# A change to a kernel

A Trainium2 kernel in raw Bass. Each change is traced through the code before it is run; then its result is given, and at the end why.

## The inputs

From the reference program:

~~~python
D_MODEL = 2048
BATCH = 1
SEQ = 256
DEPTH = 1
Q_BLOCK = 128
ROPE_THETA = 10000.0
NORM_EPS = 1e-6
MLA_HEADS = 8
MLA_NOPE_DIM = 128
MLA_ROPE_DIM = 64
MLA_V_DIM = 128
MLA_Q_LORA = 512
MLA_KV_LORA = 256
MLA_OUT = MLA_HEADS * MLA_V_DIM
DIFF_HEADS = 4
DIFF_HEAD_DIM = 128
DIFF_V_DIM = 2 * DIFF_HEAD_DIM
DIFF_W = DIFF_HEADS * 2 * DIFF_HEAD_DIM
DIFF_OUT = DIFF_HEADS * DIFF_V_DIM
MIX_WIDTH = MLA_OUT + DIFF_OUT
IN_SPLITS = (MLA_Q_LORA, MLA_KV_LORA, MLA_ROPE_DIM, DIFF_W, DIFF_W, DIFF_W)
IN_WIDTH = sum(IN_SPLITS)
MEM_TOKENS = 256
X_HEADS = 4
X_HEAD_DIM = 128
X_WIDTH = X_HEADS * X_HEAD_DIM
FFN_HIDDEN = int(math.ceil(8 * D_MODEL / 3 / 256) * 256)
PLE_DIM = 256
HEAD_DIM = 128
ATTN_HEADS = 8
RET_HEADS = 8
ATTN_WIDTH = ATTN_HEADS * HEAD_DIM
RET_WIDTH = RET_HEADS * HEAD_DIM
MIX_WIDTH_2 = ATTN_WIDTH + RET_WIDTH
IN_COLS = 3 * ATTN_WIDTH + 4 * RET_WIDTH
D_FF = -(-(8 * D_MODEL) // (3 * 256)) * 256
MOBA_BLOCK = 256
MOBA_TOPK = 3
MOBA_Q_CHUNK = 32
def setup_inputs(seed=0):
    out = dict(first_inputs(seed))
    for name, value in second_inputs(seed + 1).items():
        if name != "x":
            out[name + "_2"] = value
    return out
def setup_inputs(seed=0):
    import zlib
    import numpy as np
    out = dict(_drawn_inputs(seed))
    spreads = {}
    factors = {'g_q_lat': 8.0,
     'g_kv_lat': 8.0,
     'g_diff_sub': 3.783,
     'g_xattn': 8.0,
     'g_mem': 8.0,
     'g_ffn': 3.384,
     'q_norm_2': 8.0,
     'k_norm_2': 8.0,
     'g_ret_2': 2.997,
     'g_ple_2': 22.25,
     'b_ple_gate_2': 200.0}
    for name, (base, spread) in spreads.items():
        noise = np.random.default_rng([zlib.crc32(name.encode()), seed]).standard_normal(out[name].shape)
        drawn = base * np.exp(spread * noise) if base else spread * noise
        out[name] = __import__('jax').numpy.asarray(drawn.astype(out[name].dtype))
    for name, factor in factors.items():
        out[name] = (out[name] * factor).astype(out[name].dtype)
    return out
~~~

## The kernel

This version passes the check below. Parts that the changes do not touch are left out, as marked.

~~~python
from contextlib import ExitStack, contextmanager
import numpy as np
import concourse.bass as bass
from concourse import mybir
F32 = mybir.dt.float32
F32R = mybir.dt.float32r
I32 = mybir.dt.int32
ALU = mybir.AluOpType
ACT = mybir.ActivationFunctionType
AX = mybir.AxisListType
P = 128
T = 256
TT = T // P
D = 2048
KC = D // P
CB = 4
NB = CB * P
UK = 2
UE = UK * NB
RING = 4
MLA_H, NOPE, ROPE, Q_LAT, KV_LAT = 8, 128, 64, 512, 256
DIFF_H = 4
# ... lines 23 to 26 left out
GROUPS = (4, 4, 3)
# ... lines 28 to 32 left out
BCOLS = CB * T
# ... lines 34 to 53 left out
U_RES = D // NB * (KC // UK)
U_XO = D // NB * (CB // UK)
U_MLP = 2 * sum(GROUPS) * (KC // UK) + sum(D // NB * g * CB // UK for g in GROUPS)
U_IN2 = 14 * (KC // UK)
U_PLE = D // NB * (PLE // P // UK)
# ... lines 59 to 65 stand in the diff
    def __init__(self):
        self.fixed, self.per, self.turn = 0, 0, None
    def add(self, n=1):
        self.fixed += n
        return self.value()
# ... lines 71 to 75 left out
def turns(engine, n, counts):
# ... lines 77 to 81 left out
    for tally, per in counts.items():
        assert tally.fixed - start[tally] == per, (tally.fixed - start[tally], per)
        tally.fixed += (n - 1) * per
        tally.turn = None
FIRST_JOBS = [("diff", h) for h in range(DIFF_H)] + [("mla", h) for h in range(MLA_H)]
CROSS_JOBS = [("cross", h) for h in range(X_H)]
# ... lines 88 to 93 stand in the diff
KEPT = ("diff", "ret")
SPLIT = ("mla", "cross", "moba")
def outputs_at(n0, n_jobs, step):
    return [n for n in range(n0, n0 + n_jobs) if n - n0 + (1 if JOBS[n][0] == "ret" else 3) == step]
def two_blocks(nc: bass.Bass, stream, x_in, vectors, consts, tables, positions, out):
    with ExitStack() as ctx:
        def sb(name, shape, dt=F32):
            return ctx.enter_context(nc.sbuf_tensor(name, shape, dt))
        def sem(name):
            return ctx.enter_context(nc.semaphore(name))
# ... lines 104 to 107 left out
        norm_hi = sb("norm_hi", [P, KC * T], F32R)
        norm_lo = sb("norm_lo", [P, KC * T], F32R)
        mix_hi = sb("mix_hi", [P, KC * T], F32R)
        mix_lo = sb("mix_lo", [P, KC * T], F32R)
        heads = sb("heads", [P, 14 * BCOLS])
        tmp_a = sb("tmp_a", [P, BCOLS])
        tmp_b = sb("tmp_b", [P, BCOLS])
        tmp_c = sb("tmp_c", [P, BCOLS])
# ... lines 116 to 120 left out
        r_main = sb("r_main", [P, T + TT])
# ... lines 122 to 127 left out
        acc = ctx.enter_context(nc.psum_tensor("acc", [P, 2, BCOLS], F32))
        pt = ctx.enter_context(nc.psum_tensor("pt", [P, 2, 2 * T], F32))
        po = ctx.enter_context(nc.psum_tensor("po", [P, 2, 2 * T], F32))
        raw_landed = [sem(f"raw_landed{i}") for i in range(RING)]
# ... lines 132 to 137 left out
        raw_read = sem("raw_read")
        w_used = sem("w_used")
        block_taken = sem("block_taken")
        rows_ready = sem("rows_ready")
        squares_ready = sem("squares_ready")
        tile_squares = sem("tile_squares")
        sums_ready = sem("sums_ready")
# ... lines 145 to 148 left out
        hi_ready = sem("hi_ready")
# ... lines 150 to 153 left out
        heads_ready = sem("heads_ready")
        scores_done = sem("scores_done")
        nmax_ready = sem("nmax_ready")
        exp_ready = sem("exp_ready")
# ... lines 158 to 168 left out
        def chunks(t, first, n=CB):
            return t[:, first * T:(first + n) * T]
        def block_of(t, b):
            return t[:, bass.ds(b * BCOLS, BCOLS)]
# ... lines 173 to 184 left out
        DQ, DK, DV, QN, QR, KN, MV, KR = 0, 8, 16, 24, 32, 36, 44, 52
        XK, XV, XQ = 0, 4, 8
        AQ, AK, AV, RQ, RK, RV, RG = 0, 8, 16, 24, 32, 40, 48
        PP = 0
        NU = KC // UK
        NBD = D // NB
# ... lines 191 to 193 left out
        def _(sp):
            def load(r, slot):
                sp.dma_start(raw[:, slot, :], stream[bass.ds(r, 1)].rearrange("o p n -> (o p) n"))\
                    .then_inc(raw_landed[slot], 16)
            def load_x(b):
                sp.dma_start(block_of(x, b), block_of(x_in, b)).then_inc(x_landed[b], 16)
# ... lines 200 to 205 left out
            with sp.Fori(0, RAWS // RING - 1) as i:
                for s in range(RING):
                    sp.wait_ge(raw_read, i * RING + (s + 1))
                    load(i * RING + (RING + s), s)
            for r in range(RAWS // RING * RING, RAWS):
                sp.wait_ge(raw_read, r - RING + 1)
                load(r, r % RING)
            for b in range(NBD):
                sp.wait_ge(out_ready, b + 1)
                sp.dma_start(block_of(out, b), block_of(x, b)).then_inc(out_stored, 16)
            sp.wait_ge(out_stored, 16 * NBD)
        @block.gpsimd
        def _(pool):
# ... lines 219 to 221 left out
            pool.wait_ge(heads_ready, ROTATED_FIRST)
            pool.dma_start(tab[:, :], tables).then_inc(tab_landed, 16)
        @block.tensor
        def _(pe):
            units, blocks, operands, seen, tiles, means, rotated, spreads = (Tally() for _ in range(8))
            job = [0]
            norm, mix = (norm_hi, norm_lo), (mix_hi, mix_lo)
# ... lines 229 to 232 left out
            def one_block(n_units, act, k0=0, token_major=False, need=None, mid=None, mid_at=5):
# ... lines 234 to 236 left out
                slot = (blocks.fixed - 1) % 2
                if blocks.fixed > 2:
                    pe.wait_ge(block_taken, blocks.value(2))
                for ki in range(n_units):
                    units.add()
                    s = (units.fixed - 1) % RING
                    pe.wait_ge(raw_read, unit_split())
                    if need:
                        pe.wait_ge(*need(ki))
# ... lines 246 to 267 left out
            def released(n):
                if n >= 0:
                    kind = JOBS[n][0]
                    if kind in KEPT:
                        pe.wait_ge(kept_ready, nth(n, KEPT))
                    else:
                        pe.wait_ge(head_split, nth(n, SPLIT))
            def means_read():
                if means.fixed:
                    pe.wait_ge(ms_ready, means.fixed)
            def token_sums(src, n, ready=None, bank=0, both=False):
                if bank == 0:
                    means_read()
                released(job[0] - 1)
                released(job[0] - 2)
                if ready:
                    pe.wait_ge(*ready)
                for c in range(n):
                    last = pe.matmul(po[:, bank, 0:T], ones[:, :], src[:, c * T:(c + 1) * T],
                              start=c == 0, stop=c == n - 1, skip_group_check=True)
                for t in range(TT if both else 0):
                    for c in range(n):
                        last = pe.matmul(po[:, bank, T + t:T + t + 1], src[:, c * T + t * P:c * T + (t + 1) * P],
# ... lines 291 to 298 stand in the diff
                means_read()
                if job[0]:
                    pe.wait_ge(probsT_ready, nth(transposed[0], SOFT))
            def head_sums(src, per=1):
                pe.wait_ge(tile_squares, tiles.add())
                transposed_read()
                for h in range(4):
                    for t in range(TT):
                        for c in range(per):
                            at = (h * per + c) * T + t * P
                            last = pe.matmul(pt[:, 0, h * TT + t:h * TT + t + 1], src[:, at:at + P], ones[:, 0:1],
                                             start=h == 0 and t == 0 and c == 0, stop=c == per - 1,
                                             skip_group_check=True)
                last.then_inc(sums_done, 1)
                means.add()
            def spread():
                pe.wait_ge(inverse_ready, spreads.add())
                transposed_read()
                for h in range(4):
                    for t in range(TT):
                        at = h % 2 * T + t * P
# ... lines 320 to 334 left out
            def mlp(need):
                for g, n in enumerate(GROUPS):
# ... lines 337 to 343 left out
                    operands.add(n)
                    nd = n * CB // UK
                    with turns(pe, NBD // 2, {units: 2 * nd, blocks: 2}):
                        for _ in range(2):
# ... lines 348 to 354 stand in the diff
                    else:
                        pe.wait_ge(exp_ready, nth(n - 2, SOFT))
                if kind == "ret":
                    for kk in range(TT):
# ... lines 359 to 364 left out
                for comp in range(2 if kind == "diff" else 1):
                    parts = {"diff": [(DQ + 2 * h + comp, DK + 2 * h + comp)],
                             "mla": [(QN + h, KN + h), (QR + h // 2, KR + h % 2)],
                             "cross": [(XQ + h, XK + h)], "moba": [(AQ + h, AK + h)]}[kind]
                    for t in range(TT):
                        width = (t + 1) * P if kind == "moba" else T
                        for i, (q, k) in enumerate(parts):
                            at = (comp * TT + t) * T
# ... lines 373 to 377 left out
            def transposes(n):
# ... lines 379 to 381 left out
                pe.wait_ge(probs_ready, nth(n, SOFT))
                if n >= 2 and nth(n - 2, SOFT):
                    pe.wait_ge(probsT_ready, nth(n - 2, SOFT))
                means_read()
                prob = probs[n % 3]
# ... lines 387 to 392 left out
            def values(n):
                kind, h = JOBS[n]
                if kind == "ret":
                    pe.wait_ge(decayed_ready, nth(n, ("ret",)))
                else:
                    pe.wait_ge(probsT_ready, nth(n, SOFT))
# ... lines 399 to 401 left out
                first, width, wide = {"diff": (DV, 8 * P, 2), "mla": (MV, 8 * P, 1), "cross": (XV, 4 * P, 1),
                                      "ret": (RV, 8 * P, 1), "moba": (AV, 8 * P, 1)}[kind]
                for e in range(wide):
                    for kk in range(TT):
                        q0 = kk * P if kind in ("ret", "moba") else 0
                        v = first * T + kk * width + (h * wide + e) * P
                        last = pe.matmul(po[:, n % 2, e * T + q0:(e + 1) * T], heads[:, v:v + P],
                                         prob_t[:, kk * T + q0:(kk + 1) * T], start=kk == 0 and e == 0,
# ... lines 410 to 422 stand in the diff
                    if 2 <= i < n_jobs + 2:
# ... lines 424 to 429 stand in the diff
            one_block(NU, norm, mid=tile_sums(Q_LAT // P))
            one_block(NU, norm, mid=tile_sums(KV_LAT // P, True))
# ... lines 432 to 447 stand in the diff
            pe.wait_ge(head_split, MLA_H)
            residual(NU, mix)
            one_block(NU, norm, need=operand_need(operands.fixed), mid=added_sums())
            operands.add(NBD)
            attend(len(CROSS_JOBS))
            residual(CB // UK, mix, need=lambda ki: (head_split, MLA_H + UK * (ki + 1)))
            need = operand_need(operands.fixed)
# ... lines 455 to 460 left out
            operands.add(NBD)
            for b in range(1, 5):
                one_block(NU, norm, token_major=b == 4, mid={1: lambda: head_sums(tmp_b), 3: spread})
            one_block(NU, norm, token_major=True)
# ... lines 465 to 475 stand in the diff
            residual(NU, mix, peel=True)
# ... lines 477 to 484 stand in the diff
        def _(act):
            raws, units, taken, rows, means, nmaxs = (Tally() for _ in range(6))
            job = [0]
            def take_raw():
                raws.add()
                at = raws.fixed - 1
                turn = at // RING + 1
                if raws.turn is not None:
                    turn = raws.turn * (raws.per // RING) + turn
                act.wait_ge(raw_landed[at % RING], turn * 16)
                return raw[:, at % RING, :]
            def split(n):
                for _ in range(n):
                    if units.turn is None and units.fixed == UNITS:
                        return
                    src = take_raw()
                    units.add()
                    if units.fixed > RING:
                        act.wait_ge(w_used, units.value(RING))
                    act.activation(w_hi[:, (units.fixed - 1) % RING, :], src, ACT.Copy).then_inc(w_hi_ready, 1)
            def roots(r):
                act.wait_ge(ms_ready, means.add())
# ... lines 507 to 511 left out
            def wait_taken(n=1):
                act.wait_ge(block_taken, taken.add(n))
            def wait_rows():
                act.wait_ge(rows_ready, rows.add())
            def hi_gained(src, dst, b, name, n=CB):
                for c in range(n):
# ... lines 518 to 525 stand in the diff
                    last = act.activation(tmp_b[a + half:a + 2 * half, :], tmp_a[a:a + half, :], ACT.Copy)
                last.then_inc(swap_ready, 1)
            def residual_block(b, name):
                wait_taken()
                squares(block_of(x, b))
# ... lines 531 to 539 left out
            def mlp(last_gain):
                def pair(i, first=False):
# ... lines 542 to 546 left out
                    act.activation(tmp_b[:, :], tmp_a[:, :], ACT.Sigmoid).then_inc(func_ready, 1)
# ... lines 548 to 550 left out
                    act.activation(block_of(mix_hi, i), tmp_b[:, :], ACT.Copy).then_inc(hi_ready, 1)
                for g, n in enumerate(GROUPS):
# ... lines 553 to 564 left out
                    else:
                        for b in range(NBD):
# ... lines 567 to 572 left out
                            last.then_inc(squares_ready, 1)
                            hi_gained(block_of(x, b), norm_hi, b, "g_both")
            def exps(n):
                kind, h = JOBS[n]
                if kind == "ret":
                    return
                if n >= 3 and JOBS[n - 3][0] in SOFT:
                    act.wait_ge(trans_done, nth(n - 3, SOFT))
                act.wait_ge(nmax_ready, nth(n, SOFT))
# ... lines 582 to 588 stand in the diff
            def copy_transposed(n):
                kind, h = JOBS[n]
                if kind == "ret":
                    return
                act.wait_ge(trans_done, nth(n, SOFT))
                if n >= 2:
                    act.wait_ge(head_done, n - 1)
                dst = tmp_c[:, n % 2 * 2 * T:(n % 2 + 1) * 2 * T]
# ... lines 597 to 602 left out
            def keep(n):
                kind, h = JOBS[n]
                act.wait_ge(head_done, n + 1)
                if kind == "diff":
                    act.activation(chunks(heads, DQ + 2 * h, 2), po[:, n % 2, :], ACT.Copy).then_inc(kept_ready, 1)
                elif kind == "ret":
# ... lines 609 to 620 stand in the diff
                    if at and i in at:
                        at[i]()
                job[0] += n_jobs
            def head_squares(src, dst, kept):
                act.wait_ge(kept_ready, kept)
                act.activation(dst, src, ACT.Square).then_inc(tile_squares, 1)
            def wait_scaled():
                act.wait_ge(ms_ready, means.add())
            def head_hi(first, src, wait=wait_scaled):
                wait()
                act.activation(chunks(mix_hi, first, src.shape[1] // T), src, ACT.Copy).then_inc(kept_hi_ready, 1)
# ... lines 632 to 635 left out
            def start_squares(b):
                if b:
                    act.wait_ge(sums_ready, b)
# ... lines 639 to 648 left out
            act.activation(lam[:, 2:4], lam[:, 2:4], ACT.Exp).then_inc(func_ready, 1)
# ... lines 650 to 653 left out
            act.activation(tmp_c[:, :], tmp_a[:, :], ACT.Square).then_inc(tile_squares, 1)
# ... lines 655 to 662 left out
            act.activation(tmp_c[:, 0:2 * T], tmp_a[:, 0:2 * T], ACT.Square).then_inc(tile_squares, 1)
# ... lines 664 to 666 left out
            last.then_inc(hi_ready, 1)
            split_with_root(r_kv[:, :])
            wait_taken()
            swap(P // 2)
            for _ in range(3):
# ... lines 672 to 693 stand in the diff
            residual(NU, "g_xattn")
            split_with_root(r_main[:, 0:T])
            taken.add()
            attend(len(CROSS_JOBS))
# ... lines 698 to 704 left out
            act.activation(r_main[:, :], r_main[:, :], ACT.Sqrt).then_inc(root_ready, 1)
            split(2)
            for b in range(4):
                wait_taken()
                act.activation(tmp_b[:, :], tmp_a[:, :], ACT.Square).then_inc(tile_squares, 1)
# ... lines 710 to 714 left out
                split(4)
            taken.add(2)
            split(NU)
            with turns(act, 4, {units: NU, raws: NU, taken: 1}):
# ... lines 719 to 730 stand in the diff
                4: lambda: head_squares(chunks(heads, RQ), chunks(heads, RK), ret_kept),
                5: lambda: roots(r_head[:, :]),
# ... lines 733 to 745 stand in the diff
                else:
                    split(NU)
                wait_taken()
                for c in range(CB):
# ... lines 750 to 754 left out
        def _(dve):
            (raws, units, ends, taken, his, squared, added, sums, roots_n, swaps, funcs, rows, own,
             kept_his, means) = (Tally() for _ in range(15))
            job = [0]
# ... lines 759 to 761 left out
            def next_raw():
                raws.add()
                return raw[:, (raws.fixed - 1) % RING, :]
            def split(n):
                for _ in range(n):
                    if units.turn is None and units.fixed == UNITS:
                        return
                    src = next_raw()
                    dve.wait_ge(w_hi_ready, units.add())
                    s = (units.fixed - 1) % RING
                    dve.tensor_tensor(w_lo[:, s, :], src, w_hi[:, s, :].bitcast(F32), ALU.subtract)\
                        .then_inc(raw_read, 1)
            def block_end(n_units):
                dve.wait_ge(w_used, ends.add(n_units))
                taken.add()
                return acc[:, (taken.fixed - 1) % 2, :]
            def took(ins):
                ins.then_inc(block_taken, 1)
                dve.wait_ge(block_taken, taken.value())
# ... lines 781 to 783 left out
            def take_token_major(n_units, first, width, b, r):
                src = block_end(n_units)
                for t in range(TT):
                    at = first * T + t * width + b * NB
                    last = dve.tensor_scalar(heads[:, at:at + NB], src[:, t * NB:(t + 1) * NB],
                                             r[:, T + t:T + t + 1], None, ALU.mult)
                took(last)
# ... lines 791 to 809 left out
            def scaled(ins):
                ins.then_inc(ms_ready, 1)
                dve.wait_ge(ms_ready, means.add())
# ... lines 813 to 820 left out
            def add_squares(src=tmp_a, dst=tmp_c):
                dve.wait_ge(squares_ready, squared.add())
                if added.fixed:
                    dve.wait_ge(sums_ready, added.value())
                dve.tensor_tensor(dst[:, :], dst[:, :], src[:, :], ALU.add).then_inc(sums_ready, 1)
                added.add()
            def low(dst, src, hi, done=operand_ready):
                dve.wait_ge(hi_ready, his.add())
                dve.tensor_tensor(dst, src, hi.bitcast(F32), ALU.subtract).then_inc(done, 1)
            def low_gained(src, dst, b, name, n=CB, first=0, done=operand_ready):
                dve.wait_ge(hi_ready, his.add())
                dst_hi, dst_lo = dst
                for c in range(n):
                    at = bass.ds(b * BCOLS + (first + c) * T, T)
                    last = dve.scalar_tensor_tensor(out=dst_lo[:, at], in0=src[:, c * T:(c + 1) * T],
                                                    scalar=gain(name, b * CB + c), in1=dst_hi[:, at].bitcast(F32),
                                                    op0=ALU.mult, op1=ALU.subtract)
                last.then_inc(done, 1)
            def rotate(dst, cos, sin):
# ... lines 840 to 842 left out
                dve.tensor_tensor(dst, dst, tmp_b[:, :], ALU.add).then_inc(heads_ready, 1)
            def clear_sums(*which):
                for t in which:
                    link(dve.memset(t[:, :], 0.0))
# ... lines 847 to 857 left out
            def mlp(last_gain):
                def pair(i, first=False):
# ... lines 860 to 868 left out
                    dve.tensor_tensor(tmp_b[:, :], tmp_b[:, :], tmp_a[:, :], ALU.mult).then_inc(rows_ready, 1)
                    dve.wait_ge(rows_ready, rows.add())
                    low(block_of(mix_lo, i), tmp_b[:, :], block_of(mix_hi, i))
                for g, n in enumerate(GROUPS):
# ... lines 873 to 886 left out
                    else:
                        clear_sums(tmp_c, tmp_b)
                        with turns(dve, NBD // 2, {units: 2 * nd, raws: 2 * nd, ends: 2 * nd, taken: 2, squared: 4,
                                                   added: 4, his: 2}) as i:
                            for j in range(2):
                                split(nd)
                                b = i * 2 + j
                                take_added(nd, b)
                                add_squares()
                                add_squares(tmp_d, tmp_b)
                                low_gained(block_of(x, b), (norm_hi, norm_lo), b, "g_both")
# ... lines 898 to 904 stand in the diff
                        at = raws.fixed - 1
                        dve.wait_ge(raw_landed[at % RING], 16 * (at // RING + 1))
                        decay[0] = src
                    if n >= 2:
                        dve.wait_ge(head_done, n - 1)
                    dst = tmp_c[:, n % 2 * 2 * T:(n % 2 + 1) * 2 * T]
# ... lines 911 to 914 left out
                    if h == R_H - 1:
                        dve.wait_ge(decayed_ready, R_H)
                        dve.sem_inc(raw_read, N_DECAY)
# ... lines 918 to 932 left out
            def normalise(n):
                kind, h = JOBS[n]
                if kind == "ret":
                    return
                dve.wait_ge(exp_ready, nth(n, SOFT))
                prob = probs[n % 3]
                w = 2 * TT if kind == "diff" else TT
                sum_ = rowsum[:, n % 3, :]
                link(dve.reciprocal(sum_[:, 0:w], sum_[:, 0:w]))
                if kind == "diff":
                    link(dve.tensor_scalar(sum_[:, TT:w], sum_[:, TT:w], lam[:, 0:1], None, ALU.mult))
                    for t in range(TT):
                        p2 = chunks(prob, TT + t, 1)
                        last = dve.tensor_scalar(p2, p2, sum_[:, TT + t:TT + t + 1], None, ALU.mult)
                    link(last)
                    for t in range(TT):
                        last = dve.scalar_tensor_tensor(out=chunks(prob, t, 1), in0=chunks(prob, t, 1),
                                                        scalar=sum_[:, t:t + 1], in1=chunks(prob, TT + t, 1),
                                                        op0=ALU.mult, op1=ALU.add)
                else:
                    for t in range(TT):
                        p = prob[:, t * T:t * T + ((t + 1) * P if kind == "moba" else T)]
                        last = dve.tensor_scalar(p, p, sum_[:, t:t + 1], None, ALU.mult)
                last.then_inc(probs_ready, 1)
            def split_head(n):
# ... lines 958 to 969 stand in the diff
                    if at and i in at:
                        at[i]()
                job[0] += n_jobs
            def diff_scale():
# ... lines 974 to 979 left out
            def ret_scale(half):
# ... lines 981 to 987 left out
                dve.tensor_tensor(o, o, g, ALU.mult).then_inc(rows_ready, 1)
                dve.wait_ge(rows_ready, rows.add())
            def kept_low(first, src):
                n = src.shape[1] // T
                dve.wait_ge(kept_hi_ready, kept_his.add())
                dve.tensor_tensor(chunks(mix_lo, first, n), src, chunks(mix_hi, first, n).bitcast(F32), ALU.subtract)\
                    .then_inc(operand_ready, 1)
# ... lines 995 to 1012 left out
            dve.tensor_copy(lam[:, 2:4], po[:, 1, 0:2]).then_inc(rows_ready, 1)
            dve.wait_ge(rows_ready, rows.add())
# ... lines 1015 to 1043 left out
            dve.tensor_scalar(tab[:, :], angle, PI_IN, -PI_IN, ALU.min, ALU.max).then_inc(rows_ready, 1)
# ... lines 1045 to 1059 left out
            last.then_inc(heads_ready, 1)
            split_with_norm(r_kv, KV_LAT, True)
            take_scaled(NU, tmp_a[:, :], r_main)
            rotate(chunks(heads, DQ), cos_w, sin_w)
            for b in range(1, 4):
                split(NU)
# ... lines 1066 to 1074 stand in the diff
            take_scaled(2, tmp_a[:, :], r_aux)
            rotate(chunks(heads, QR), cos_n, sin_n)
            for b in range(2):
                split(1)
                take_scaled(1, chunks(heads, KN + b * CB), r_kv)
# ... lines 1080 to 1097 stand in the diff
            take_token_major(NU, XV, 4 * P, 0, r_aux)
            residual(NU, "g_xattn")
            split_with_norm(r_main, D)
            take_scaled(NU, chunks(heads, XQ), r_main)
            attend(len(CROSS_JOBS))
# ... lines 1103 to 1107 left out
            dve.tensor_scalar(r_main[:, :], po[:, 1, 0:T + TT], 1.0 / D, None, ALU.mult).then_inc(ms_ready, 1)
# ... lines 1109 to 1111 left out
            dve.tensor_scalar(r_main[:, :], r_main[:, :], EPS, None, ALU.add).then_inc(rows_ready, 1)
            dve.wait_ge(rows_ready, rows.add())
# ... lines 1114 to 1142 left out
            with turns(dve, 2, {units: 2 * NU, raws: 2 * NU, ends: 2 * NU, taken: 2, swaps: 2, own: 2}) as i:
                for j in range(2):
                    split(NU)
                    take_scaled(NU, tmp_a[:, :], r_main)
# ... lines 1147 to 1159 stand in the diff
                7: lambda: ret_scale(0),
# ... lines 1161 to 1174 stand in the diff
                else:
                    split(NU)
                take_scaled(NU, tmp_a[:, :], r_main)
                dve.wait_ge(func_ready, funcs.add())
                link(dve.tensor_tensor(tmp_b[:, :], tmp_b[:, :], block_of(heads, b), ALU.mult))
                dve.tensor_tensor(block_of(x, b), block_of(x, b), tmp_b[:, :], ALU.add).then_inc(out_ready, 1)
            assert units.fixed == UNITS and raws.fixed == RAWS
def weight_units(w, columns=None):
    if columns is not None:
        w = w[:, columns]
    k, n = w.shape
    return w.reshape(k // P // UK, UK, P, n // NB, NB).transpose(3, 0, 2, 1, 4).reshape(-1, P, UE)
# ... lines 1187 to 1189 left out
def mlp_units(gate, up, down):
    parts, b0 = [], 0
# ... lines 1192 to 1200 left out
def decays():
    gamma = 1.0 - 2.0 ** (-5.0 - np.arange(R_H))
    rel = np.arange(T)[None, :] - np.arange(T)[:, None]
    d = np.where(rel >= 0, gamma[:, None, None] ** np.maximum(rel, 0), 0.0) * P ** -0.5
    return d.reshape(R_H // 2, 2, TT, P, T).transpose(0, 3, 1, 2, 4).reshape(R_H // 2, P, UE).astype(np.float32)
def stream_of(a):
    rope0 = Q_LAT + KV_LAT
    rope = rope0 + np.arange(ROPE)
    partner = rope0 + (np.arange(ROPE) + ROPE // 2) % ROPE
    in_cols = np.concatenate([np.arange(rope0), rope, rope, partner, partner,
                              np.arange(rope0 + ROPE, rope0 + ROPE + 3 * 1024)])
# ... lines 1212 to 1230 stand in the diff
    return THETA ** -(np.arange(0, dim, 2) / dim)
def constants():
    con = np.zeros((P, C_N), np.float32)
    con[:, C_IDENT:C_IDENT + P] = np.eye(P)
# ... lines 1235 to 1248 left out
    return np.concatenate(out, axis=1).astype(np.float32)
# ... lines 1250 to 1266 left out
~~~

## The check

Each version is built for the chip and then run in the instruction-level simulator with its race detector on. The run must end, and the outputs must be finite and agree with the reference within bounds. A version can fail by a data race, a semaphore race, a deadlock, NaN or inf, wrong values, a read of memory that it has not written, or a refusal by the build. The simulator fills memory that was never written with NaN and refuses most reads of bytes that still belong to an earlier tile. The race detector takes semaphore waits and drains, with what follows from them, as order. Queue order serves between TensorE's matmuls and transposes, except in the row-tile case below; on another engine it does not order a compute instruction's write after an earlier compute instruction's read, whatever the distance. It also counts as data races, when nothing orders them, two engines on one PSUM bank and 32-partition quadrant, reads included; two matmuls from different row tiles of one tiling mode into one bank and quadrant; and two Pool instructions in which different Q7 cores both read or both write the same 16 partitions, the cores being counted from each operand's start partition. A wait on an engine's compute instruction covers its earlier compute instructions. Most reads of SBUF or PSUM bytes last written under another tensor's name are refused, padding included.

## Change 1, to the kernel above

~~~diff
--- before.py
+++ after.py
@@ -59,7 +59,7 @@
 UNITS = U_IN + U_UQ + U_UKV + 2 * U_X + U_RES + U_X + U_XO + U_MLP + U_IN2 + U_RES + U_MLP + U_PLE + U_RES
 AT_MEM = U_IN + U_UQ + U_UKV + RING
 AT_DECAY = AT_MEM - RING + 2 * U_X + U_RES + U_X + U_XO + U_MLP + U_IN2 + RING
-AT_P = AT_DECAY - RING + U_RES + U_MLP + RING
+AT_P = AT_DECAY
 N_MEM, N_DECAY, N_P = D * T // P // UE, R_H // 2, 1
 RAWS = UNITS + N_MEM + N_DECAY + N_P
 class Tally:
@@ -88,6 +88,8 @@
 SECOND_JOBS = [("ret", h) for h in range(R_H)] + [("moba", h) for h in range(A_H)]
 JOBS = FIRST_JOBS + CROSS_JOBS + SECOND_JOBS
 SCALE = {"mla": (NOPE + ROPE) ** -0.5, "diff": P ** -0.5, "cross": P ** -0.5, "moba": P ** -0.5}
+def slot_of(n):
+    return (n + (n < len(FIRST_JOBS))) % 2
 def nth(n, kinds):
     return sum(kind in kinds for kind, _ in JOBS[:n + 1])
 SOFT = ("diff", "mla", "cross", "moba")
@@ -291,8 +293,8 @@
                                          ones[:, 0:1], start=False, stop=c == n - 1, skip_group_check=True)
                 last.then_inc(sums_done, 1)
                 means.add()
-            def added_sums(both=False):
-                return lambda: token_sums(tmp_c, CB, (sums_ready, seen.add(NBD)), both=both)
+            def added_sums(both=False, src=tmp_c):
+                return lambda: token_sums(src, CB, (sums_ready, seen.add(NBD)), both=both)
             def tile_sums(n, both=False):
                 return lambda: token_sums(tmp_c, n, (tile_squares, tiles.add()), both=both)
             def transposed_read():
@@ -348,7 +350,7 @@
                             one_block(nd, mix, need=down)
             def scores(n):
                 kind, h = JOBS[n]
-                slot = n % 2
+                slot = slot_of(n)
                 if n >= 2:
                     if JOBS[n - 2][0] == "ret":
                         pe.wait_ge(decayed_ready, nth(n - 2, ("ret",)))
@@ -410,13 +412,16 @@
                                          stop=kk == TT - 1, skip_group_check=True)
                 last.then_inc(head_done, 1)
                 job[0] = n + 1
-            def attend(n_jobs, at=None):
+            def first_scores():
+                assert slot_of(job[0]) == blocks.fixed % 2
+                pe.wait_ge(block_taken, blocks.fixed - 1)
+                pe.wait_ge(heads_ready, rotated.fixed)
+                scores(job[0])
+            def attend(n_jobs, at=None, after=None, started=False):
                 n0 = job[0]
                 pe.wait_ge(block_taken, blocks.fixed)
-                if rotated.fixed:
-                    pe.wait_ge(heads_ready, rotated.fixed)
                 for i in range(n_jobs + 3):
-                    if i < n_jobs:
+                    if started <= i < n_jobs:
                         scores(n0 + i)
                     if at and i in at:
                         at[i]()
@@ -424,6 +429,8 @@
                         transposes(n0 + i - 2)
                     for n in outputs_at(n0, n_jobs, i):
                         values(n)
+                    if after and i in after:
+                        after[i]()
             pe.wait_ge(lam_ready, 1)
             pe.matmul(po[:, 1, 0:2], ones[:, :], lam[:, 0:2], start=True, stop=True).then_inc(sums_done, 1)
             one_block(NU, norm, need=operand_need(0), mid=added_sums(True))
@@ -432,16 +439,17 @@
             one_block(NU, norm)
             one_block(NU, norm)
             one_block(NU, norm)
-            one_block(NU, norm, token_major=True)
-            one_block(NU, norm, token_major=True)
             operands.add(NBD + 2)
             for _ in range(3):
                 one_block(Q_LAT // P // UK, mix, need=lambda ki: (operand_ready, NBD + 2))
             for i in range(4):
                 one_block(1, mix, k0=CB, token_major=i >= 2)
             rotated.add(ROTATED_FIRST)
-            attend(len(FIRST_JOBS), {7: lambda: head_sums(chunks(heads, DK, 8), 2), 9: spread})
-            one_block(NU, norm, need=lambda ki: (raw_read, AT_MEM + ki * UK // CB + 1), mid=added_sums(True))
+            one_block(NU, norm, token_major=True)
+            one_block(NU, norm, token_major=True, mid=first_scores, mid_at=3)
+            attend(len(FIRST_JOBS), {7: lambda: head_sums(chunks(heads, DK, 8), 2), 9: spread}, started=True)
+            one_block(NU, norm, need=lambda ki: (raw_read, AT_MEM + ki * UK // CB + 1),
+                      mid=added_sums(True, chunks(heads, DV)))
             one_block(NU, norm, token_major=True)
             operands.add(1)
             pe.wait_ge(operand_ready, operands.fixed)
@@ -465,11 +473,19 @@
             with turns(pe, 2, {units: 2 * NU, blocks: 2}):
                 one_block(NU, norm)
                 one_block(NU, norm)
-            for b in range(4):
-                one_block(NU, norm, token_major=b < 2)
             rotated.add(ROTATED_SECOND)
+            one_block(NU, norm)
+            one_block(NU, norm)
+            one_block(NU, norm, token_major=True)
+            one_block(NU, norm, token_major=True, mid=first_scores)
+            def embedding():
+                pe.wait_ge(exp_ready, nth(len(JOBS), SOFT))
+                one_block(1, norm, need=lambda ki: (raw_read, AT_P + N_MEM + N_DECAY + N_P))
+            last_step = len(SECOND_JOBS) + 2
             attend(len(SECOND_JOBS), {5: lambda: head_sums(chunks(heads, RK)), 7: spread,
-                                      9: lambda: head_sums(chunks(heads, RK + 4)), 11: spread})
+                                      9: lambda: head_sums(chunks(heads, RK + 4)), 11: spread},
+                   {last_step - 2: embedding, last_step - 1: embedding, last_step: embedding}, started=True)
+            embedding()
             operands.add(2)
             pe.wait_ge(operand_ready, operands.fixed)
             pe.wait_ge(head_split, nth(len(JOBS), SPLIT))
@@ -477,8 +493,6 @@
             need = operand_need(operands.fixed)
             operands.add(NBD)
             mlp(need)
-            for _ in range(NBD):
-                one_block(1, mix, need=lambda ki: (raw_read, AT_P + N_MEM + N_DECAY + N_P))
             residual(NU, norm, need=operand_need(operands.fixed), mid=added_sums())
             assert units.fixed == UNITS
         @block.scalar
@@ -518,8 +532,8 @@
                     last = act.activation(dst[:, bass.ds(b * BCOLS + c * T, T)], src[:, c * T:(c + 1) * T], ACT.Copy,
                                           scale=gain(name, b * CB + c))
                 last.then_inc(hi_ready, 1)
-            def squares(src):
-                act.activation(tmp_a[:, :], src, ACT.Square).then_inc(squares_ready, 1)
+            def squares(src, dst=tmp_a[:, :]):
+                act.activation(dst, src, ACT.Square).then_inc(squares_ready, 1)
             def swap(half):
                 for a in range(0, P, 2 * half):
                     act.activation(tmp_b[a:a + half, :], tmp_a[a + half:a + 2 * half, :], ACT.Copy)
@@ -582,7 +596,7 @@
                 prob = probs[n % 3]
                 for i in range(2 * TT if kind == "diff" else TT):
                     width = (i + 1) * P if kind == "moba" else T
-                    last = act.activation(prob[:, i * T:i * T + width], acc[:, n % 2, i * T:i * T + width], ACT.Exp,
+                    last = act.activation(prob[:, i * T:i * T + width], acc[:, slot_of(n), i * T:i * T + width], ACT.Exp,
                                           bias=nmax[:, n % 3, i:i + 1], scale=SCALE[kind],
                                           accum_out=rowsum[:, n % 3, i:i + 1])
                 last.then_inc(exp_ready, 1)
@@ -609,12 +623,12 @@
                     act.activation(chunks(heads, RQ + h, 1), po[:, n % 2, 0:T], ACT.Copy).then_inc(kept_ready, 1)
                 else:
                     act.activation(chunks(mix_hi, h, 1), po[:, n % 2, 0:T], ACT.Copy).then_inc(hi_ready, 1)
-            def attend(n_jobs, at=None):
+            def attend(n_jobs, at=None, started=False):
                 n0 = job[0]
                 for i in range(n_jobs + 3):
                     if 2 <= i < n_jobs + 2:
                         copy_transposed(n0 + i - 2)
-                    if i < n_jobs:
+                    if started <= i < n_jobs:
                         exps(n0 + i)
                     for n in outputs_at(n0, n_jobs, i):
                         keep(n)
@@ -672,22 +686,27 @@
                 split(NU)
                 wait_taken()
                 swap(P // 2)
-            split(2 * NU + 4)
-            taken.add(4)
+            split(4)
+            taken.add(2)
             split(2)
             wait_taken()
             swap(ROPE // 2)
+            split(4 + NU)
+            taken.add(6)
             split(4)
-            taken.add(4)
+            exps(0)
+            split(4)
+            def memory(m):
+                src = take_raw()
+                wait_rows()
+                squares(src, chunks(heads, DV + CB))
+                hi_gained(src, norm_hi, m, "g_mem")
             attend(len(FIRST_JOBS), {
                 6: lambda: head_squares(chunks(heads, DQ, 8), chunks(heads, DK, 8), DIFF_H),
                 7: lambda: roots(r_head[:, :]),
-                10: lambda: head_hi(8, chunks(heads, DQ, 8))})
-            for m in range(N_MEM):
-                src = take_raw()
-                wait_rows()
-                squares(src)
-                hi_gained(src, norm_hi, m, "g_mem")
+                10: lambda: head_hi(8, chunks(heads, DQ, 8)),
+                11: lambda: memory(0), 12: lambda: memory(1), 13: lambda: memory(2), 14: lambda: memory(3)},
+                   started=True)
             split_with_root(r_aux[:, :])
             taken.add(2)
             split(NU)
@@ -719,12 +738,15 @@
                 split(NU)
                 wait_taken()
                 swap(P // 2)
-            taken.add(2)
-            split(2 * NU)
             for b in range(2):
                 split(NU)
                 wait_taken()
                 act.activation(tmp_b[:, :], tmp_a[:, :], ACT.Sigmoid).then_inc(func_ready, 1)
+            split(2 * NU)
+            taken.add(2 + NBD)
+            def embedding():
+                src = take_raw()
+                act.activation(norm_hi[:, 0:2 * T], src[:, 0:2 * T], ACT.Copy).then_inc(hi_ready, 1)
             raws.add(N_DECAY)
             ret_kept = DIFF_H + 4
             attend(len(SECOND_JOBS), {
@@ -733,13 +755,11 @@
                 8: lambda: (means.add(), head_hi(8, chunks(heads, RQ), wait_rows),
                             head_squares(chunks(heads, RQ + 4), chunks(heads, RK + 4), ret_kept + 4)),
                 9: lambda: roots(r_head[:, :]),
-                12: lambda: (means.add(), head_hi(12, chunks(heads, RQ + 4), wait_rows))})
+                12: lambda: (means.add(), head_hi(12, chunks(heads, RQ + 4), wait_rows)),
+                13: embedding, 17: lambda: split(1), 18: lambda: split(1)}, started=True)
+            split(2)
             residual(NU, "g_ffn_2")
             mlp("g_ple_2")
-            src = take_raw()
-            act.activation(mix_hi[:, 0:2 * T], src[:, 0:2 * T], ACT.Copy).then_inc(hi_ready, 1)
-            split(NBD)
-            taken.add(NBD)
             for b in range(NBD):
                 if b == 0:
                     split_with_root(r_main[:, 0:T])
@@ -898,7 +918,7 @@
             def maxima(n):
                 kind, h = JOBS[n]
                 dve.wait_ge(scores_done, n + 1)
-                s = acc[:, n % 2, :]
+                s = acc[:, slot_of(n), :]
                 if kind == "ret":
                     if h % 2 == 0:
                         src = next_raw()
@@ -958,12 +978,12 @@
                 kind, h = JOBS[n]
                 if kind in SPLIT:
                     low(chunks(mix_lo, h, 1), po[:, n % 2, 0:T], chunks(mix_hi, h, 1), head_split)
-            def attend(n_jobs, at=None):
+            def attend(n_jobs, at=None, started=False):
                 n0 = job[0]
                 for i in range(n_jobs + 4):
-                    if i < n_jobs:
+                    if started <= i < n_jobs:
                         maxima(n0 + i)
-                    if 1 <= i <= n_jobs:
+                    if 1 + started <= i <= n_jobs:
                         normalise(n0 + i - 1)
                     for n in outputs_at(n0, n_jobs, i - 1):
                         split_head(n)
@@ -1066,9 +1086,6 @@
                 take_scaled(NU, tmp_a[:, :], r_main)
                 rotate(chunks(heads, DQ + b * CB), cos_w, sin_w)
             for b in range(2):
-                split(NU)
-                take_token_major(NU, DV, 8 * P, b, r_main)
-            for b in range(2):
                 split(2)
                 take_scaled(2, chunks(heads, QN + b * CB), r_aux)
             split(2)
@@ -1080,18 +1097,29 @@
             for b in range(2):
                 split(1)
                 take_token_major(1, MV, 8 * P, b, r_kv)
+            split(NU)
+            take_token_major(NU, DV, 8 * P, 0, r_main)
+            split(4)
+            maxima(0)
+            split(2)
+            normalise(0)
+            split(2)
+            take_token_major(NU, DV, 8 * P, 1, r_main)
+            mem_sums, mem_squares = chunks(heads, DV), chunks(heads, DV + CB)
+            def memory(m):
+                if m == 0:
+                    clear_sums(mem_sums)
+                dve.engine_nop().then_inc(rows_ready, 1)
+                rows.add()
+                src = next_raw()
+                add_squares(mem_squares, mem_sums)
+                low_gained(src, (norm_hi, norm_lo), m, "g_mem", done=raw_read)
             attend(len(FIRST_JOBS), {
                 7: lambda: head_mean_squares(2 * P, EPS_DIFF),
                 8: lambda: head_inverses(1.0 - LAMBDA_INIT),
                 9: diff_scale,
-                11: lambda: kept_low(8, chunks(heads, DQ, 8))})
-            clear_sums(tmp_c)
-            for m in range(N_MEM):
-                dve.engine_nop().then_inc(rows_ready, 1)
-                rows.add()
-                src = next_raw()
-                add_squares()
-                low_gained(src, (norm_hi, norm_lo), m, "g_mem", done=raw_read)
+                11: lambda: (kept_low(8, chunks(heads, DQ, 8)), memory(0)),
+                12: lambda: memory(1), 13: lambda: memory(2), 14: lambda: memory(3)}, started=True)
             split_with_norm(r_aux, D, True)
             take_scaled(NU, chunks(heads, XK), r_aux)
             split(NU)
@@ -1147,13 +1175,21 @@
                     rotate(block_of(heads, i * 2 + (RQ // CB + j)), cos_n, sin_n)
             for b in range(2):
                 split(NU)
-                take_token_major(NU, RV, 8 * P, b, r_main)
-            for b in range(2):
-                split(NU)
                 take_scaled(NU, tmp_a[:, :], r_main)
                 dve.wait_ge(func_ready, funcs.add())
                 dve.tensor_tensor(chunks(heads, RG + b * CB), tmp_a[:, :], tmp_b[:, :], ALU.mult)\
                     .then_inc(heads_ready, 1)
+            split(NU)
+            take_token_major(NU, RV, 8 * P, 0, r_main)
+            split(NU)
+            maxima(job[0])
+            take_token_major(NU, RV, 8 * P, 1, r_main)
+            def embedding_low():
+                src = next_raw()
+                low(norm_lo[:, 0:2 * T], src[:, 0:2 * T], norm_hi[:, 0:2 * T], raw_read)
+            def embedding(b):
+                split(1)
+                took(dve.tensor_copy(block_of(heads, PP // CB + b), block_end(1)))
             attend(len(SECOND_JOBS), {
                 5: lambda: head_mean_squares(P, EPS),
                 6: head_inverses,
@@ -1161,14 +1197,11 @@
                 9: lambda: (kept_low(8, chunks(heads, RQ)), head_mean_squares(P, EPS)),
                 10: head_inverses,
                 11: lambda: ret_scale(1),
-                13: lambda: kept_low(12, chunks(heads, RQ + 4))})
+                13: lambda: kept_low(12, chunks(heads, RQ + 4)), 14: embedding_low,
+                17: lambda: embedding(0), 18: lambda: embedding(1), 19: lambda: embedding(2)}, started=True)
+            embedding(3)
             residual(NU, "g_ffn_2")
             mlp("g_ple_2")
-            src = next_raw()
-            low(mix_lo[:, 0:2 * T], src[:, 0:2 * T], mix_hi[:, 0:2 * T], raw_read)
-            for b in range(NBD):
-                split(1)
-                took(dve.tensor_copy(block_of(heads, b), block_end(1)))
             for b in range(NBD):
                 if b == 0:
                     split_with_norm(r_main, D)
@@ -1212,19 +1245,22 @@
     uq_cols = np.concatenate([by_head(0, MLA_H, NOPE + ROPE, 0, NOPE), by_head(0, MLA_H, NOPE + ROPE, NOPE, ROPE)])
     ukv_cols = np.concatenate([by_head(0, MLA_H, 2 * P, 0, P), by_head(0, MLA_H, 2 * P, P, P)])
     ukv = a["w_ukv"][0][:, ukv_cols]
-    parts = [weight_units(a["w_in"][0], in_cols), weight_units(a["w_uq"][0], uq_cols), weight_units(ukv),
+    w_in = weight_units(a["w_in"][0], in_cols)
+    values = len(w_in) - 2 * (KC // UK)
+    in2_cols = np.concatenate([np.arange(3 * 1024 + 2048), 6 * 1024 + np.arange(1024), 5 * 1024 + np.arange(1024)])
+    parts = [w_in[:values], weight_units(a["w_uq"][0], uq_cols), weight_units(ukv), w_in[values:],
              weight_units(a["w_xk"][0]), weight_units(a["w_xv"][0]), weight_units(a["w_out"][0]),
              weight_units(a["w_xq"][0]), weight_units(a["w_xo"][0]),
              *mlp_units(a["w_gate"][0], a["w_up"][0], a["w_down"][0]),
-             weight_units(a["w_in_2"][0]), weight_units(a["w_o_2"][0]),
+             weight_units(a["w_in_2"][0], in2_cols), weight_units(a["w_ple_proj_2"][0]), weight_units(a["w_o_2"][0]),
              *mlp_units(a["w_gate_2"][0], a["w_up_2"][0], a["w_down_2"][0]),
-             weight_units(a["w_ple_proj_2"][0]), weight_units(a["w_ple_gate_2"][0])]
+             weight_units(a["w_ple_gate_2"][0])]
     w = np.concatenate(parts)
     assert len(w) == UNITS
     mem = chunked(a["mem"][0]).reshape(P, N_MEM, UE).transpose(1, 0, 2)
     p = chunked(a["p_2"][0, 0])
     p = np.concatenate([p, p], axis=1)[None]
-    return np.concatenate([w[:AT_MEM], mem, w[AT_MEM:AT_DECAY], decays(), w[AT_DECAY:AT_P], p, w[AT_P:]])
+    return np.concatenate([w[:AT_MEM], mem, w[AT_MEM:AT_DECAY], decays(), p, w[AT_DECAY:]])
 def vectors_of(a):
     return np.concatenate([np.asarray(a[name]).reshape(n, P).T for name, n in VECTORS], axis=1)
 def frequencies(dim):
~~~

### Trace

1. Hunks.
- `AT_P = AT_DECAY`: stream position of p.
- `slot_of`: the `acc` slot is flipped for jobs 0 to 11.
- `added_sums` takes `src`.
- PE `scores` uses `slot_of`.
- `first_scores`; `attend` gains `after` and `started` and loses its `heads_ready` wait.
- PE first layer: DV blocks move last, `scores(0)` is a mid; memory sums come from `heads` DV.
- PE second layer: RG before RV; four `embedding` blocks read `norm`.
- Old PLE blocks removed.
- ACT: `squares` takes `dst`; `exps` slot; `started`; new splits; `memory` in steps 11 to 14; reordered sigmoids; `embedding` writes `norm_hi`.
- DVE: `maxima` slot; `started`; DV takes moved; `memory`; RV takes; `embedding_low`, `embedding` into `heads` chunks 0 to 15.
- `stream_of` reordered.

2. Slot assertion. First-layer blocks: 6 of w_in (8 less 2 DV), 3 uq, 4 ukv, 2 DV = 15. In the mid `blocks.fixed` = 15, `slot_of(0)` = 1, 15 % 2 = 1. Block 15 uses slot 0, block 14 slot 1; `block_taken >= 14` frees slot 1 for `scores(0)`. Second layer: 15 + 2 + 4 + 1 + 4 = 26; mlp 22 + 12 gives 60; plus 14 gives 74. Job 16: `slot_of` = 0, 74 % 2 = 0. Block 74 uses slot 1. Both assertions hold.

3. Slot reuse, first layer. `scores(1)` writes slot 0 after `block_taken >= 15`. The next block, 16, writes slot 1. Job 10 has slot 1, job 11 slot 0. PE has passed `probs_ready` for job 11 in `transposes(11)`, which follows `exp_ready` of 11 and so of 10. Cross jobs 12 and 13 wait on `exp_ready` of n-2 and on `block_taken`. No overlap.

4. Deadlock around `scores(0)`. ACT splits: 4, 2 (ahead by four, covering the 4 ukv units), then `4 + NU` = 12 covers DV0 and four units of DV1, then 4 more (rest of DV1), `exps(0)`, then 4 ahead. Total 4+2+12+4+4 = 26; old total 20+2+4 = 26. `taken`: 2+1+6 = 9, old 4+1+4 = 9. Unit 7 of DV1 needs `w_used` of unit 3. With `mid_at=3` the mid comes at ki 3; PE needs only `block_taken >= 14` and `heads_ready`, both given by DVE before its `split(4)`. DVE `maxima(0)` waits on scores after splitting DV1 units 0 to 3, which include ki 3. `normalise(0)` after units 4, 5 needs `exps(0)`, after ACT's unit 7, which needs PE to finish unit 3: available. The exact place of `mid` within the unit is in left-out lines 246 to 267.

5. Does `exps(0)` on slot 1 collide with PE on slot 0? `acc` slot is 1024 fp32 = 2 banks each; the banks are disjoint. With `started`, DVE `attend` starts `maxima(1)` at i = 1 and `normalise(1)` at i = 2; `normalise(0)` was done by hand. `probs` and `nmax` are defined in left-out lines; whether `probs[0]` aliases a buffer live during DV1 is not printed.

6. Memory in steps 11 to 14. DV region is chunks 16 to 23, last read by `values(3)` on PE at step 6. DVE `clear_sums(mem_sums)` at step 11 follows `split_head(7)` (n - n0 + 3 = 10), which waits on `hi_ready` from `keep(7)`, which waits `head_done >= 8`. So the PE reads are ordered before the memset. `link` orders memset before `rows_ready`. ACT `squares` into DV+CB follows `wait_rows`.

7. `mem_squares` reuse: ACT `squares` of m+1 waits `rows_ready` from `engine_nop` issued after `add_squares(m)`; a wait on an engine's compute instruction covers its earlier compute instructions. Closed. `add_squares` chains through `sums_ready`. `norm_hi` is last read by block 15, taken by DVE before `attend`, and ACT waits on DVE rows after that.

8. Counter order of `hi_ready`. ACT step i: `keep(i-3)`, then at[i]. Sequence: keep(8), mem0, keep(9), mem1, keep(10), mem2, keep(11), mem3. DVE step i: `split_head(i-4)`, then at[i]. Step 11: split_head(7), memory(0); step 12: split_head(8). DVE thus consumes in order: 7, mem0, 8, mem1, 9, mem2, 10, mem3, 11. With keep(7) as count k, ACT gives keep(8) = k+1, mem0 = k+2. DVE `low_gained` of memory(0) waits `hi_ready >= k+1`.

9. Following that. Count k+1 is `keep(8)`, issued by ACT at step 11 before `memory(0)`. `hi_gained(src, norm_hi, 0, "g_mem")` raises k+2 only after `wait_rows`, `squares` and four copies. DVE `memory(0)`: `add_squares` waits `squares_ready`, which covers the square but not the later copies. Then `low_gained` waits k+1, already met, and reads `dst_hi[:, at]` of `norm_hi` block 0 while ACT writes it. Check of ACT's loop: `for n in outputs_at(n0, n_jobs, i): keep(n)` then `if at and i in at`; for mla `n - n0 + 3 == step`, step 11 gives n = 8. DVE uses `outputs_at(n0, n_jobs, i - 1)`, i = 11 gives n = 7. The offset is real.

10. Do the other ACT/DVE pairs show the usual shift? `head_hi` at ACT 10 pairs with `kept_low` at DVE 11; `embedding` at ACT 13 pairs with `embedding_low` at DVE 14. Check of the latter: moba job index j has keep at ACT step j+3; step 13: keep(10), embedding. DVE step 14: split_head(10), embedding_low. Consistent. The memory pair uses equal steps, 11 and 11, so it lacks the shift. Nothing else orders `hi_gained` before `low_gained`: between them DVE waits only on `squares_ready`, `sums_ready` and the too-low `hi_ready`. The same holds for m = 1, 2, 3. `split_head(8)` waits k+2, later than needed, harmless; the total is unchanged.

11. Deadlock before it? ACT `memory(0)` needs DVE step 11's nop, after `maxima(11)`, `normalise(10)`, `split_head(7)`, `kept_low`; these need ACT steps 10 or earlier. `rows` counts pair in order. The raw for memory 0 follows four look-ahead units: `AT_MEM` includes `RING`; its load needs `raw_read` of the first look-ahead unit, split by DVE only later in `split_with_norm`? DVE splits here total 8+4+2+2 = 16, equal to the old 16, so its lead is as before; the starting lead is in left-out lines, and `next_raw` in the old order also came at `AT_MEM`, so DVE has consumed all raws before it. No hang.

12. Rest, briefly. PE `embedding` after step 16 waits all `exp_ready`; block 75 uses slot 0. DVE writes chunks 0 to 15 (AQ, AK) after scores are done. `AT_P + N_MEM + N_DECAY + N_P` matches decays then p. `in2_cols` puts RG before RV. These come after the first attention.

13. Forecast: steps 8 to 10 give an unordered ACT write and DVE read of `norm_hi` in `memory(0)`, present on every schedule and met in the first layer. A data race should be reported first; wrong values would follow.

Verdict before the run: it fails with a data race (chance of passing: 4 in 100).

### Result

The version failed with a data race.

~~~text
RaceCondition: Single-core race (core 0)
READ(norm_hi) without proper synchronization with prior op WRITE(norm_hi) which is Activation instruction #179, but this READ is only synchronized with Activation instructions through #178.
Prior Instruction I-13925 : ACT Activation out=[dt.float32r@norm_hi_set:[[4096, 128], [1, 256]]] in=[dt.float32@raw_set+2048:[[4096, 128], [1, 256]], 0, dt.float32@vec_set+38:[[182, 128], [1, 1]], 0] func=ActivationFunctionType.Copy 
Current Instruction I-17450 : DVE TensorScalarPtr wait:S[hi_ready]>=11 out=[dt.float32r@norm_lo_set:[[4096, 128], [1, 256]]] in=[dt.float32@raw_set+2048:[[4096, 128], [1, 256]], dt.float32@vec_set+38:[[182, 128], [1, 1]], dt.float32@norm_hi_set:[[4096, 128], [1, 256]]] op0=AluOpType.mult reverse0=False op1=AluOpType.subtract reverse1=False apply_transpose=False is_tensor_scalar_addr=False is_scalar_tensor_tensor=True is_tensor_tensor_scan=False negate_second_output=False 
~~~

## Trying a fix

Steps 8 to 10 found it. In the message, `I-17450` is the DVE `low_gained` in `memory(0)`; its `hi_ready>=11` is step 9's k+1, the count of `keep(8)`. `I-13925`, ACT #179, is the chunk 0 copy of `hi_gained`, beyond #178. DVE `memory` must run one step later, as the other pairs do.

~~~diff
--- before.py
+++ after.py
@@ -1119,6 +1119,7 @@
                 8: lambda: head_inverses(1.0 - LAMBDA_INIT),
                 9: diff_scale,
-                11: lambda: (kept_low(8, chunks(heads, DQ, 8)), memory(0)),
-                12: lambda: memory(1), 13: lambda: memory(2), 14: lambda: memory(3)}, started=True)
+                11: lambda: kept_low(8, chunks(heads, DQ, 8)),
+                12: lambda: memory(0), 13: lambda: memory(1), 14: lambda: memory(2), 15: lambda: memory(3)},
+                   started=True)
             split_with_norm(r_aux, D, True)
             take_scaled(NU, chunks(heads, XK), r_aux)
~~~

DVE now takes `hi_ready` in the order 7, 8, mem0, 9, mem1, 10, mem2, 11, mem3, which is ACT's order. Its loop has steps 0 to 15, so `memory(3)` runs. ACT `memory(0)` waits for a nop behind `normalise(11)` and `split_head(8)`, whose ACT work is already issued, so no cycle forms. The `embedding` pair is already shifted. The remaining risk is a second fault, such as an alias of `probs` in left-out lines. Chance of passing: 82 in 100.

The patched version passed the check.

The pass confirms the cause and the one-step shift of DVE's `memory` calls; the patched version was not run on a chip. The patch cures the fault: each `low_gained` now waits for its own `hi_gained`. The first nop comes one DVE step later, behind `normalise(11)` and `split_head(8)`, and `memory(3)` falls in DVE's last step. All four calls still run inside the attention loop.

## Why change 1 failed

The rule comes from the code: `hi_ready` is one counter, so a DVE wait is early if its count is reached before the ACT instruction whose output it needs has completed. `his.add()` asks for one more count at each wait, so here DVE's waits are all matched to their own producers only if they come in the order of ACT's increments in `keep` and `hi_gained`. The passing kernel ran `memory` after `attend`, when every `keep` had its `split_head`. The Trainium skill, "Trainium Architecture — The Big Picture", states that engines synchronize only through semaphores, so a chip could subtract stale `norm_hi` (not run).

The trace in hindsight. Step 4 is false in part: it gives DVE no lead. `AT_MEM` includes `RING`, and DVE's `next_raw` in `memory(0)` takes the raw at `AT_MEM`, so DVE runs four units ahead. Its `split(4)` before `maxima(0)` covers DV1 units 4 to 7, and the `split(2)` before `normalise(0)` covers the first two look-ahead units, not units 4 and 5. The step's finding of no deadlock stands. Steps 8 to 10 decided the case and hold. Steps 2 (block counts of `mlp`), 4 (place of `mid`), 5 (aliasing of `probs[0]`), 6 (`link`) and 11 (DVE's starting lead) rested on left-out lines. The doubts of steps 4 and 5 concern lines that the repair does not touch, so the pass of the patched version closes them for the simulator only. The trace named no second fault, and the run showed none.

To carry over. When work is moved into the `at` steps of an attention loop and two engines pair through one counting semaphore, write out the increments and the waits in order on both engines. Check that each wait's count is no lower than the one that its own producer reaches. Where the consumer loop lags by a step and its counts advance by one at each wait, as here, shifting its inserted work by that step restores the match.
